# A change to a kernel

A Trainium2 kernel in raw Bass. Each change is traced through the code before it is run; then its result is given, and at the end why.

## The inputs

From the reference program:

~~~python
D_MODEL = 1024
BATCH = 1
SEQ = 1024
DEPTH = 1
HEAD_DIM = 64
A_HEADS = 8
B_HEADS = 8
IDX_HEADS = 8
IDX_DIM = 64
DILATED_PATTERNS = ((128, 1), (512, 4), (2048, 16))
TOPK_MAX = 256
D_A = A_HEADS * HEAD_DIM
D_B = B_HEADS * HEAD_DIM
D_FF = ((8 * D_MODEL + 767) // 768) * 256
ROPE_THETA = 10000.0
RMS_EPS = 1e-6
BLOCK = 128
ATTN_SCALE = HEAD_DIM ** -0.5
IDX_SCALE = (IDX_DIM ** -0.5) * (IDX_HEADS ** -0.5)
IN_SPLITS = (D_A, D_A, D_A, D_B, HEAD_DIM, HEAD_DIM, IDX_HEADS * IDX_DIM, IDX_DIM, IDX_HEADS, D_MODEL, D_MODEL)
IN_OFFSETS = tuple(int(o) for o in np.cumsum(IN_SPLITS)[:-1])
D_IN = int(sum(IN_SPLITS))
MLA_HEADS = 4
MLA_NOPE = 128
MLA_ROPE = 64
MLA_V = 128
Q_LORA = D_MODEL // 4
KV_LORA = D_MODEL // 8
MLA_QK = MLA_NOPE + MLA_ROPE
MLA_WIDTH = MLA_HEADS * MLA_V
DIFF_HEADS = 4
DIFF_D = 64
DIFF_V = 2 * DIFF_D
DIFF_QK_WIDTH = DIFF_HEADS * 2 * DIFF_D
DIFF_WIDTH = DIFF_HEADS * DIFF_V
MIX_WIDTH = MLA_WIDTH + DIFF_WIDTH
D_FF_2 = 4 * D_MODEL
def setup_inputs(seed=0):
    out = dict(first_inputs(seed))
    for name, value in second_inputs(seed + 1).items():
        if name != "x":
            out[name + "_2"] = value
    return out
def setup_inputs(seed=0):
    import zlib
    import numpy as np
    out = dict(_drawn_inputs(seed))
    spreads = {}
    factors = {'norm_mix': 4.861,
     'norm_ffn': 2.951,
     'attn_norm_w_2': 2.816,
     'q_a_norm_w_2': 8.0,
     'kv_a_norm_w_2': 8.0,
     'mla_q_norm_w_2': 8.0,
     'mla_k_norm_w_2': 8.0,
     'diff_q_norm_w_2': 5.674,
     'diff_k_norm_w_2': 6.226,
     'diff_out_norm_w_2': 41.178,
     'mlp_norm_w_2': 9.195}
    for name, (base, spread) in spreads.items():
        noise = np.random.default_rng([zlib.crc32(name.encode()), seed]).standard_normal(out[name].shape)
        drawn = base * np.exp(spread * noise) if base else spread * noise
        out[name] = __import__('jax').numpy.asarray(drawn.astype(out[name].dtype))
    for name, factor in factors.items():
        out[name] = (out[name] * factor).astype(out[name].dtype)
    return out
~~~

## The kernel

This version passes the check below. Parts that the changes do not touch are left out, as marked.

~~~python
from contextlib import ExitStack
import math
import numpy as np
import concourse.bass as bass
from concourse import mybir
F32 = mybir.dt.float32
F32R = mybir.dt.float32r
I32 = mybir.dt.int32
ACT = mybir.ActivationFunctionType
ALU = mybir.AluOpType
AX = mybir.AxisListType
P = 128
T = 1024
D = 1024
QT = T // P
DC = D // P
HALF = 512
CH = P * DC
HD = 64
# ... lines 20 to 23 left out
ATTN_SCALE = HD ** -0.5
# ... lines 25 to 28 left out
MASKED = -1e30
UNREACHABLE = -3e38
# ... lines 31 to 33 left out
GAINS = {"mix": (0, 8), "ffn": (8, 8), "final": (16, 8), "attn2": (24, 8), "mlp2": (32, 8), "q_a": (40, 2),
         "kv_a": (42, 1), "mq_n": (43, 1), "mq_r": (44, 1), "mk_n": (45, 1), "mk_r": (46, 1), "dq": (47, 1),
         "dk": (48, 1), "dout": (49, 1), "both": (50, 8)}
def shape_constants():
# ... lines 38 to 42 left out
    cos_t = np.concatenate([cos, cos, cos, cos], 0)
    sin_t = np.concatenate([-sin, sin, -sin, sin], 0)
    dist = np.arange(P)[:, None] + 896 - np.arange(T)[None, :]
    count = ((dist <= 128).astype(int) + ((dist % 4 == 0) & (dist <= 512)) + (dist % 16 == 0)) * (dist >= 0)
    abias = np.where(count > 0, np.log(np.maximum(count, 1)) / ATTN_SCALE, MASKED).astype(f)
    causal = np.where(np.arange(P)[None, :] > np.arange(P)[:, None], UNREACHABLE, 0.0).astype(f)
# ... lines 49 to 53 left out
    blocks = np.kron(np.eye(2), np.ones((64, 64))).astype(f)
    return {"cos_t": cos_t, "sin_t": sin_t, "abias": abias, "causal": causal, "onehot": onehot,
            "ident": np.eye(P, dtype=f), "blocks": blocks}
class Signal:
    def __init__(self, sem, known):
        self.sem, self.known, self.count = sem, known, 0
    def mark(self, *key, by=1):
        self.count += by
        self.known[key] = self.count
        return self.sem, by
    def at(self, *key):
        return self.sem, self.known.get(key, 1) if self.known is not None else 1
    def loop(self, *key, total):
        self.known[key] = self.count
# ... lines 68 to 75 left out
def _emit(nc, ctx, known, a):
    base0 = (nc.sbuf_base + 63) // 64 * 64
    def at(name, offset, shape, dt=F32):
        return nc.alloc_sbuf_tensor_at(name, shape, dt, offset=base0 + offset)
    K = 1024
    G1, G2, WB, M0, X0, R0 = 0, 64 * K, 128 * K, 152 * K, 152 * K + 7424, 184 * K + 7424
    g1h, g1l = at("g1_hi", G1, [P, DC, T], F32R), at("g1_lo", G1 + 32 * K, [P, DC, T], F32R)
# ... lines 83 to 87 left out
    ident = at("ident_sb", M0 + 4096, [P, P])
    ones = at("ones_sb", M0 + 4608, [P, P])
    blocks = at("blocks_sb", M0 + 5120, [P, P])
    causal = at("causal_sb", M0 + 5632, [P, P])
    gains = at("gains", M0 + 6144, [P, 58])
    eps_c = at("eps_c", M0 + 6400, [P, 1])
    lam_v = at("lam_v", M0 + 6464, [HD, 8])
# ... lines 95 to 105 left out
    cosr, sinr = at("cos_r", R0, [P, T]), at("sin_r", R0 + 4 * K, [P, T])
    rot1, rot2 = at("rot1", R0 + 8 * K, [P, T]), at("rot2", R0 + 12 * K, [P, T])
    qab = [at(f"qa{s}", G2 + 4 * K * s, [P, T]) for s in range(2)]
    kab = [at(f"ka{s}", G2 + 8 * K + 4 * K * s, [P, T]) for s in range(2)]
    vab = [at(f"va{s}", G2 + 16 * K + 4 * K * s, [P, QT, P]) for s in range(2)]
    kib = at("ki_b", G2 + 8 * K, [P, T])
    qbb = [at(f"qb{c}", G2 + 4 * K * c, [P, T]) for c in range(4)]
    kbb = at("kb_b", G2 + 16 * K, [P, T])
    vbb = at("vb_b", G2 + 20 * K, [P, QT, HD])
    prob = [at(f"prob{s}", G2 + 24 * K + 8 * K * s, [P, 2, T]) for s in range(2)]
    rel = [at(f"rel{s}", G2 + 24 * K + 4 * K * s, [P, T]) for s in range(2)]
    wif = at("wi_f", G2 + 32 * K, [P, T])
    pt = [at(f"pt{s}", G2 + 40 * K + 2 * K * s, [P, HALF]) for s in range(3)]
# ... lines 119 to 135 stand in the diff
    nb = {k: {"sq": [at(f"sq_{k}{s}", o + 4 * K * s, [P, T]) for s in range(2)],
              "ss": at(f"ss_{k}", o + 8 * K, [P, T]), "rt": at(f"rt_{k}", o + 12 * K, [P, T])} for k, o in NB.items()}
    nb["f"] = {"sq": [at(f"sq_f{s}", G1 + 24 * K + 4 * K * s, [P, T]) for s in range(2)],
               "ss": at("ss_f", G1 + 56 * K, [P, T]), "rt": at("rt_f", G1 + 60 * K, [P, T])}
    r_fin, dvraw = nb["f"]["rt"], at("dv_raw", G1 + 52 * K, [P, T])
    tg, tsil, tact = at("t_g", R0, [P, T]), at("t_silu", R0 + 4 * K, [P, T]), at("t_act", R0 + 8 * K, [P, T])
    dprob = [[at(f"dprob{s}{m}", G1 + 16 * K * s + 8 * K * m, [P, 2, T]) for m in range(2)] for s in range(2)]
    dqb = [at(f"dq{s}", G1 + 32 * K + 4 * K * s, [P, T]) for s in range(2)]
    dkb = [at(f"dk{s}", G1 + 40 * K + 4 * K * s, [P, T]) for s in range(2)]
    dvb = [at(f"dv{s}", G1 + 48 * K + 4 * K * s, [P, QT, P]) for s in range(2)]
    dpt = [at(f"dpt{s}", G1 + 56 * K + 2 * K * s, [P, HALF]) for s in range(3)]
# ... lines 147 to 185 left out
    big = [ctx.enter_context(nc.psum_tensor(f"big{s}", [P, T], F32)) for s in range(2)]
    tbank = [ctx.enter_context(nc.psum_tensor(f"tbank{s}", [P, HALF], F32)) for s in range(2)]
    obank = [ctx.enter_context(nc.psum_tensor(f"obank{s}", [P, HALF], F32)) for s in range(2)]
    def dram(name, shape):
        return nc.dram_tensor(name, shape, F32, kind="Internal").ap()
    x_spill = dram("x_spill", [DC, P, T])
# ... lines 192 to 195 left out
    def sig(name):
        return Signal(ctx.enter_context(nc.semaphore(name)), known.setdefault(name, {}))
    w_in_dma = [sig(f"w_loaded{s}") for s in range(2)]
    s_whi, s_wlo = sig("w_hi_done"), sig("w_lo_done")
    s_big = sig("big_done")
    s_rel = sig("big_released")
    s_arel = sig("big_read_act")
    s_tb, s_te = sig("tbank_done"), sig("tbank_read")
# ... lines 204 to 210 stand in the diff
    s_bl = [sig(f"bias_loaded{s}") for s in range(2)]
    s_gsp = [sig(f"gate_spilled{s}") for s in range(2)]
    s_gl = [sig(f"gate_loaded{s}") for s in range(2)]
    s_dup = sig("key_duplicated")
    s_tabl = sig("tables_loaded")
    s_out = [sig(f"out_stored{s}") for s in range(2)]
    s_nh, s_sq = sig("norm_hi"), sig("norm_square")
    s_nl = sig("norm_lo")
# ... lines 219 to 230 left out
    s_mm, s_msq = sig("max_prepared"), sig("head_squares")
# ... lines 232 to 303 left out
    for n, (f0, fn) in enumerate(groups2):
        for f in range(fn):
            std(f"up2_{f0 + f}", a["w_up_2"][0], P * (f0 + f))
        for j in range(DC):
# ... lines 308 to 317 stand in the diff
    add("rope", "qi1")
    add("kiwi")
    add("lam")
# ... lines 321 to 336 left out
            counts += [(P * (i + 1) / 960 + 0.2, "count", bit, i, tiles) for i in tiles]
# ... lines 338 to 384 left out
    def attend(units, filler, late, before=None):
# ... lines 386 to 455 left out
    for tiles, after in zip(batches[1:], ranks[1:]):
# ... lines 457 to 581 left out
    def step_of(s):
# ... lines 583 to 591 left out
        tiles, cols_ = (2 * g, 2 * g + 1), slice(2 * P * g, 2 * P * g + 2 * P)
# ... lines 593 to 663 left out
    def ss_of(key):
        return {"kv_a": sskv, "q_a": ssq}.get(key) or nb_of(key)["ss"]
    def root_of(key):
        if {"ffn": "mlp1", "mlp2": "mlp2"}.get(key) in BLOCKED:
            return crow[1]
        return nb_of(key)["rt"]
    def r_of(key):
        return {"kv_a": rkv, "final": r_fin}.get(key, r_rep)
    def load_bias(sp, h):
# ... lines 673 to 678 stand in the diff
            return chunk_of(x[0], x[1:])
        return None if (stage, *x) in begun else chunk_of(stage, x)
    pair = {}
    block = ctx.enter_context(nc.Block())
    @block.tensor
    def _(pe):
# ... lines 685 to 690 left out
        def take(key, by):
            b = 1 - job["bank"] if job and job["bank"] is not None else (0 if used[0] <= used[1] else 1)
            if holder[b] is not None:
                last, reader = holder[b]
                pe.wait_ge(*reader.at(*last))
            holder[b] = (key, by)
            finished(b)
            pair[key] = b
            return big[b]
# ... lines 700 to 726 left out
        def weight_job(name, key, m, terms, by=s_rel, end=True):
# ... lines 728 to 740 left out
        def full_product(key, by, terms, ready=None):
# ... lines 742 to 749 left out
        def sum_of_squares(key):
            pe.wait_ge(*s_ss.at(key, DC - 2))
            full_product(("ss", key), s_arel, [(ones[:, :], ss_of(key)[:, :]), (ones[:, :], nb_of(key)["sq"][(DC - 1) % 2][:, :])],
                         ready=s_sq.at(key, DC - 1))
        def to_tokens(name, src, r0, m, ready, per_bank):
            pe.wait_ge(*ready)
            for b in range(QT // per_bank):
                if tn[0] >= 2:
                    pe.wait_ge(s_te.sem, tn[0] - 1)
                for q in range(per_bank):
                    i = per_bank * b + q
                    ins = pe.transpose(tbank[tn[0] % 2][:, m * q:m * q + m], src[r0:r0 + m, P * i:P * i + P],
# ... lines 762 to 768 stand in the diff
            if tag not in seen:
                seen.add(tag)
                for w in waits:
                    pe.wait_ge(*w)
        for stage, *x in S:
            if stage == "biasrow":
# ... lines 775 to 781 stand in the diff
                    ins.then_inc(*s_big.mark("br", h, q))
            elif stage == "lam":
                pe.wait_ge(*s_mm.at("lamp"))
                out = take(("lam",), s_arel)
                pe.matmul(out[:, 0:2], ones[0:HD, :], lam_v[:, 4:6], start=True, stop=True).then_inc(*s_big.mark("lam"))
# ... lines 787 to 795 stand in the diff
                n = {"q_a": 2, "kv_a": 1}.get(key, DC)
                if key in ("ffn", "mlp2"):
                    if {"ffn": "mlp1", "mlp2": "mlp2"}[key] not in BLOCKED:
# ... lines 799 to 801 left out
                full_product(("ss", key), s_rel if key == "attn2" else s_arel, [(ones[:, :], ss_of(key)[:, :])])
            elif stage in ("rope", "lin"):
                name, = x
                norm = "mix" if name[:2] in ("qi", "va", "qa", "ka", "qb") else "attn2"
                gh, gl = (g1h, g1l) if norm == "mix" else (g2h, g2l)
                first = name in ("qi0", "dv0")
                weight_job(name, (name,), P, chunk_terms(gh, gl, ready=(lambda k: s_nl.at(norm, k)) if first else None),
# ... lines 809 to 941 left out
            elif stage in BLOCKED:
# ... lines 943 to 977 left out
                for gi, (f0, fn) in enumerate(groups1 if one else groups2):
                    gh, gl = down_buffers(stage, gi)
                    w1 = first_down(stage) + DC * gi
                    b1 = s_big.loop(stage, "down", gi, total=DC)
# ... lines 982 to 1000 left out
            elif stage in ("mlp1", "mlp2"):
# ... lines 1002 to 1007 left out
                for gi, (f0, fn) in enumerate(groups):
# ... lines 1009 to 1022 left out
                    b1 = s_big.loop(stage, "down", gi, total=n_down)
# ... lines 1024 to 1073 left out
    def _(act):
# ... lines 1075 to 1083 left out
        def norm(key, j, xj, ready, gain, dest, free=(), scale=1.0):
            act.wait_ge(*ready)
            for f in free:
                act.wait_ge(*f)
            g = GAINS[gain][0] + j
            n = nb_of(key)
            last = key in ("ffn", "mlp2") and j == DC - 1
            for part in ("square", "hi") if last else ("hi", "square"):
                if part == "hi" and dest is not None:
                    act.activation(dest, xj, ACT.Copy, scale=gains[:, g:g + 1]).then_inc(*s_nh.mark(key, j))
                if part == "square":
                    if j >= 2:
                        act.wait_ge(*s_ss.at(key, j - 2))
                    act.activation(n["sq"][j % 2][:, :], xj, ACT.Square, scale=scale).then_inc(*s_sq.mark(key, j))
        def weight_hi(stage, q, n):
# ... lines 1099 to 1106 left out
            act.activation(ah[q][:, :], az[q][:, :] if src is None else src, ACT.Copy).then_inc(*s_ah.mark(stage, q, n))
        def read_bank(key, dest, width, free=()):
# ... lines 1109 to 1114 left out
            act.activation(dest, src, ACT.Copy).then_inc(*s_te.mark(*key))
            tn[0] += 1
        def root(key, mean, dest, free=(), final=None):
            final = dest if final is None else final
# ... lines 1119 to 1124 left out
            act.activation(dest, big[pair[key]][:, :], ACT.Ln, scale=mean, bias=eps_c[:, :]).then_inc(*s_arel.mark(*key))
            act.wait_ge(*s_arel.at(*key))
            act.activation(final, dest, ACT.Exp, scale=-0.5).then_inc(*s_r.mark(*key))
# ... lines 1128 to 1130 left out
        def take_out(key, rows):
# ... lines 1132 to 1137 left out
            act.activation(zb[0:rows, :], big[pair[key]][0:rows, :], ACT.Copy).then_inc(*s_arel.mark(*key))
            swap_log.append(key)
        exps, scales = [], []
        def scale_next():
# ... lines 1142 to 1144 left out
            for lane, i, m in lanes(st, 0):
                p, c = st["prob"][0][n % 2][:, lane, 0:keys(st, i)], 4 * (n % 2) + 2 * lane
                act.activation(p, p, ACT.Copy, scale=rc[:, c:c + 1]).then_inc(*s_nrm.mark(s, lane))
# ... lines 1148 to 1152 left out
        act.wait_ge(*s_mm.at("ones"))
        for stage, *x in S:
# ... lines 1155 to 1166 left out
            if stage == "gate":
# ... lines 1168 to 1174 left out
                act.activation(gst(j)[:, :], big[pair[(name,)]][:, :], ACT.Copy).then_inc(*s_arel.mark(name))
            elif stage == "lin" and x[0][:2] == "va":
                name, = x
                act.wait_ge(*s_big.at(name))
                if name != "va0":
                    act.wait_ge(*s_tb.at("t", f"va{int(name[2:]) - 1}", 1))
# ... lines 1181 to 1188 stand in the diff
            elif stage == "xin":
                j, = x
# ... lines 1191 to 1199 stand in the diff
                act.activation(u[:, :], t[:, :], ACT.Ln, scale=1 / D, bias=eps_c[:, :]).then_inc(*s_arel.mark("ln", "attn2"))
                act.wait_ge(*s_arel.at("ln", "attn2"))
                act.activation(u[:, :], u[:, :], ACT.Exp, scale=-0.5).then_inc(*s_r.mark("ss", "attn2"))
            elif stage == "ss":
                key, = x
                root(("ss", key), {"q_a": 1 / 256, "kv_a": 1 / 128}.get(key, 1 / D), root_of(key)[:, :],
                     [s_rel.at("kr"), s_hn.at("do", 3)] if key == "q_a" else [], final=r_of(key)[:, :])
# ... lines 1207 to 1218 left out
            elif stage == "idx":
                c, = x
                for hh in range(2):
                    for i in range(2, QT):
# ... lines 1223 to 1227 left out
                        act.activation(rel[rn[0] % 2][:, 0:n], big[pair[key]][:, 0:n], ACT.Relu).then_inc(*s_arel.mark(*key))
# ... lines 1229 to 1253 left out
            elif stage == "ysplit":
                act.wait_ge(*s_oe.at(b_steps[-1]))
                for j in range(DC):
                    act.activation(g2h[:, j, :], ya[:, j, :] if j < 4 else yb[:, j - 4, :], ACT.Copy).then_inc(*s_yh.mark(j))
            elif stage == "y2split":
# ... lines 1259 to 1262 left out
                act.activation(g1h[:, j, :], ym[:, j, :] if j < 4 else yd[:, j - 4, :], ACT.Copy).then_inc(*s_yh.mark("y2", j))
            elif stage == "up":
# ... lines 1265 to 1269 left out
                act.activation(g1h[:, j, :], ta[:, :], ACT.Copy).then_inc(*s_mgh.mark("m", j))
            elif stage in blocked_outs:
# ... lines 1272 to 1275 left out
                def square():
                    if j >= 2:
                        act.wait_ge(*s_ss.at(key, j - 2))
                    act.activation(nb_of(key)["sq"][j % 2][:, :], xres[:, j, :], ACT.Square).then_inc(*s_sq.mark(key, j))
                def half_hi(q, at_j, part):
                    gc = GAINS[key][0] + at_j
                    act.activation(bh[q][:, at_j % 4, :], xres[:, at_j, part], ACT.Copy,
                                   scale=gains[:, gc:gc + 1]).then_inc(*s_bh.mark(stage, q, at_j % 4))
# ... lines 1284 to 1389 left out
            elif stage in ("mlp1", "mlp2"):
# ... lines 1391 to 1393 left out
                for gi, (f0, fn) in enumerate(groups1 if one else groups2):
# ... lines 1395 to 1419 left out
                    b1 = s_big.base(stage, "down", gi)
# ... lines 1421 to 1477 left out
            elif stage == "mn3":
# ... lines 1479 to 1488 left out
                act.activation(hi[h % 2][:, :], z[h % 2][:, :], ACT.Copy).then_inc(*s_mhi.mark(which, h))
# ... lines 1490 to 1499 left out
    def _(dve):
        def step(ins, *key):
            ins.then_inc(*s_dv.mark(*key))
            dve.wait_ge(s_dv.sem, s_dv.count)
        rot_log = []
        on = [0]
        def rope(key, z, rows, ready):
# ... lines 1507 to 1515 left out
            dve.tensor_tensor(rot1[0:rows, :], z[0:rows, :], cosr[0:rows, :], ALU.mult).then_inc(*s_cos.mark(*key))
        def norm_lo(key, j, xj, gain, hi, lo):
            g = GAINS[gain][0] + j
            dve.wait_ge(*s_nh.at(key, j))
            dve.scalar_tensor_tensor(out=lo, in0=xj, scalar=gains[:, g:g + 1], in1=hi.bitcast(F32), op0=ALU.mult,
                                     op1=ALU.subtract).then_inc(*s_nl.mark(key, j))
        def block_operands(stage, key, j):
            jj = j % 4
            gain = lambda at_j: gains[:, GAINS[key][0] + at_j:GAINS[key][0] + at_j + 1]
            def half_lo(q, at_j, part):
                dve.wait_ge(*s_bh.at(stage, q, at_j % 4))
                dve.scalar_tensor_tensor(out=bl[q][:, at_j % 4, :], in0=xres[:, at_j, part], scalar=gain(at_j),
                                         in1=bh[q][:, at_j % 4, :].bitcast(F32), op0=ALU.mult,
                                         op1=ALU.subtract).then_inc(*s_blo.mark(stage, q))
            if j < 4:
                dve.tensor_tensor(bz[T1][:, jj, :], xres[:, j, 0:HALF], xres[:, j, HALF:T],
                                  ALU.subtract).then_inc(*s_bf.mark(stage, T1, jj))
                half_lo(B11, j, slice(0, HALF))
            else:
# ... lines 1535 to 1539 left out
                dve.tensor_tensor(bl[T1][:, jj, :], bz[T1][:, jj, :], bh[T1][:, jj, :].bitcast(F32),
                                  ALU.subtract).then_inc(*s_blo.mark(stage, T1))
                half_lo(B21, j, slice(0, HALF))
            if j == DC - 1:
                for n in range(4):
                    half_lo(B22, 4 + n, slice(HALF, T))
                for q, at_j in ((T4, 4), (T3, 0)):
                    for n in range(4):
                        dve.scalar_tensor_tensor(out=bz[q][:, n, :], in0=xres[:, at_j + n, 0:HALF], scalar=gain(at_j + n),
                                                 in1=bz[T2][:, n, :], op0=ALU.mult,
                                                 op1=ALU.subtract).then_inc(*s_bf.mark(stage, q))
# ... lines 1551 to 1556 left out
        dve.memset(eps_c[:, :], EPS).then_inc(*s_mm.mark("ones"))
        dve.wait_ge(*s_cst[0].at())
        dve.wait_ge(*s_mm.at("ones"))
        for stage, *x in S:
            if stage == "biasrow":
                h, = x
                if h == 0:
                    dve.tensor_copy(ohr[:, :], oh[:, :])
                    for n in range(4):
                        ins = dve.tensor_scalar(tabf[:, 2 * n:2 * n + 2], ones[0:HD, 0:2], tab[:, n:n + 1], 1.0 / ATTN_SCALE, ALU.mult, ALU.mult)
                    step(ins, "tf")
                    step(dve.tensor_copy(tabh[:, :], tabf[:, :]), "th")
# ... lines 1569 to 1576 stand in the diff
                step(dve.tensor_scalar(gains[:, g:g + 1], gains[:, g:g + 1], 1.0 - LAM_INIT, None, ALU.mult), "gain")
                g, ga, gb = (GAINS[n][0] for n in ("both", "final", "attn2"))
                step(dve.tensor_tensor(gains[:, g:g + DC], gains[:, ga:ga + DC], gains[:, gb:gb + DC], ALU.mult), "gains")
                dve.tensor_tensor(lam_v[:, 4:6], lam_v[:, 0:4:2], lam_v[:, 1:4:2], ALU.mult).then_inc(*s_mm.mark("lamp"))
                dve.wait_ge(*s_arel.at("lam"))
                dve.scalar_tensor_tensor(out=lam_e[:, 2:3], in0=lam_e[:, 1:2], scalar=LAM_INIT, in1=lam_e[:, 0:1],
                                         op0=ALU.subtract, op1=ALU.subtract).then_inc(*s_fin.mark("lam"))
            elif stage == "xin":
                j, = x
# ... lines 1586 to 1598 stand in the diff
                if key == "final":
                    dve.wait_ge(*s_r.at("ss", key))
                    step(dve.tensor_tensor(t[:, :], r_fin[:, :], r_fin[:, :], ALU.mult), "r_fin squared")
                elif key == "attn2":
                    dve.wait_ge(*s_big.at("ss", key))
                    dve.tensor_tensor(t[:, :], big[pair[("ss", key)]][:, :], t[:, :], ALU.mult).then_inc(*s_rel.mark("ss", key))
# ... lines 1605 to 1608 left out
            elif stage == "tables":
                if x[0] == "b1":
                    dve.wait_ge(*s_tabl.at(x[0]))
# ... lines 1612 to 1627 left out
            elif stage == "lin" and x[0][:2] != "va":
# ... lines 1629 to 1639 left out
                if name == "dv0":
                    dve.wait_ge(*s_big.at("dv0"))
                    dve.tensor_copy(dvraw[:, :], big[pair[("dv0",)]][:, :]).then_inc(*s_rel.mark("dv0"))
# ... lines 1643 to 1653 left out
            elif stage == "krope":
                scaled(("kr",), krz[:, :], big[pair[("kr",)]][:, :], r_rep[:, :], s_sq.at("q_a", 1), s_nl.at("q_a", 1))
                dve.wait_ge(*s_rel.at("kr"))
                dve.wait_ge(*s_tabl.at("b2"))
# ... lines 1658 to 1676 left out
            elif stage == "idx":
                c, = x
                dve.wait_ge(*s_te.at("t", "wi", 0))
                for hh in range(2):
                    for i in range(2, QT):
# ... lines 1682 to 1686 left out
                        dve.wait_ge(*s_arel.at(*key))
# ... lines 1688 to 1719 left out
                        dve.wait_ge(*s_tk.at("count", bit, tiles[-1]))
# ... lines 1721 to 1844 left out
            elif stage in BLOCKED:
# ... lines 1846 to 1858 left out
                def add(m, what, dest, one_, other, *waits, op=ALU.add):
                    for w in waits:
                        dve.wait_ge(*w)
                    if isinstance(other, int):
                        dve.wait_ge(s_st.sem, st0 + 7 * m + other + 1)
                    dve.tensor_tensor(dest, one_, banks[other] if isinstance(other, int) else other, op).then_inc(*s_dr.mark(stage, m, what))
# ... lines 1865 to 1879 left out
                for m in range(NJ):
                    final = m == NJ - 1
# ... lines 1882 to 1932 left out
            elif stage in ("mlp1", "mlp2"):
                one = stage == "mlp1"
                for gi, (f0, fn) in enumerate(groups1 if one else groups2):
# ... lines 1936 to 1961 left out
                    b1 = s_big.base(stage, "down", gi)
# ... lines 1963 to 2022 left out
            elif stage == "mn3" and x[0] == "k":
                h = x[1]
                dve.wait_ge(*s_mhi.at("k", "rope", h))
                dve.tensor_tensor(rkl[h % 2][:, :], rkz[h % 2][:, :], rk[h % 2][:, :].bitcast(F32), ALU.subtract).then_inc(*s_mlk.mark("k", h))
                dve.wait_ge(*s_mhi.at("k", h))
                dve.tensor_tensor(knl[h % 2][:, :], kz[h % 2][:, :], knh[h % 2][:, :].bitcast(F32), ALU.subtract).then_inc(*s_mlk.mark("kr", h))
            elif stage == "yout":
# ... lines 2030 to 2033 left out
                dve.tensor_copy(yst[j % 2][:, :, :].rearrange("p i m -> p (i m)"), big[pair[("yout", j)]][:, :]).then_inc(*s_rel.mark("yout", j))
    @block.gpsimd
    def _(pool):
        def split(w):
# ... lines 2038 to 2041 left out
            pool.tensor_tensor(w_lo[s][:, :], w_raw[s][:, :], w_hi[s][:, :].bitcast(F32), ALU.subtract).then_inc(*s_wlo.mark(w))
# ... lines 2043 to 2047 left out
        def weight_lo(stage, n, q):
# ... lines 2049 to 2053 left out
            pool.tensor_tensor(al[q][:, :], az[q][:, :] if src is None else src, ah[q][:, :].bitcast(F32),
                               ALU.subtract).then_inc(*s_al.mark(stage, n, q))
# ... lines 2056 to 2073 left out
        def add_squares(key, j):
# ... lines 2075 to 2077 left out
            pool.wait_ge(*s_sq.at(key, j))
# ... lines 2079 to 2085 left out
        def rope_add(key, dest, rows, free):
            pool.wait_ge(*s_swap.at(*key))
            if by_pool(key):
                pool.wait_ge(s_rot.sem, s_rot.count)
            if by_pool(key):
                pool.tensor_tensor(rot1[0:rows, :], zb[0:rows, :], cosr[0:rows, :], ALU.mult).then_inc(*s_cosp.mark(*key))
            pool.wait_ge(*cos_of(key).at(*key))
            pool.tensor_tensor(rot2[0:rows, :], rot2[0:rows, :], sinr[0:rows, :], ALU.mult).then_inc(*s_sin.mark(*key))
# ... lines 2094 to 2097 left out
        for stage, *x in S:
            if weights_at(stage, x) and in_turn(W[weights_at(stage, x)] + 1):
                split(W[weights_at(stage, x)] + 1)
# ... lines 2101 to 2106 stand in the diff
                pool.wait_ge(*s_arel.at(name))
                pool.tensor_tensor(z[:, :], z[:, :], r_rep[:, :], ALU.mult).then_inc(*s_gt.mark(name))
            elif stage == "rope":
                name, = x
# ... lines 2111 to 2121 left out
            elif stage == "mn3" and x[0] == "q":
# ... lines 2123 to 2125 left out
                pool.wait_ge(s_wlo.sem, s_wlo.count)
                pool.tensor_tensor(qrl[r, :], qrt[r, :], rq[h % 2][r, :].bitcast(F32), ALU.subtract).then_inc(*s_mlq.mark("rope", h))
                pool.wait_ge(*s_mhi.at("q", h))
                pool.wait_ge(*s_mlq.at("rope", h))
                pool.tensor_tensor(qnl[h % 2][:, :], qz[h % 2][:, :], qnh[h % 2][:, :].bitcast(F32), ALU.subtract).then_inc(*s_mlq.mark("q", h))
            elif stage == "up":
                j, = x
                pool.wait_ge(*s_mgh.at("m", j))
                pool.tensor_tensor(g1l[:, j, :], ta[:, :], g1h[:, j, :].bitcast(F32), ALU.subtract).then_inc(*s_mgl.mark("m", j))
# ... lines 2135 to 2163 left out
            elif stage in ("mlp1", "mlp2"):
                one = stage == "mlp1"
                for gi, (f0, fn) in enumerate(groups1 if one else groups2):
# ... lines 2167 to 2174 left out
                    with pool.Fori(0, n_up // 2, 1) as i:
                        for u in range(2):
                            sl = (w0 + u + 1) % 2
                            pool.wait_ge(s_whi.sem, i * 2 + (w0 + u + 2))
                            pool.tensor_tensor(w_lo[sl][:, :], w_raw[sl][:, :], w_hi[sl][:, :].bitcast(F32),
                                               ALU.subtract).then_inc(s_wlo.sem, 1)
# ... lines 2181 to 2183 left out
                            elif one:
                                pool.wait_ge(s_mgh.sem, i + (h0 + 1))
                                pool.tensor_tensor(g1l[:, i, :], tact[:, :], g1h[:, i, :].bitcast(F32),
                                                   ALU.subtract).then_inc(s_mgl.sem, 1)
                            else:
                                pool.wait_ge(s_mgh.sem, i * 2 + (h0 + u + 1))
                                pool.tensor_tensor(g1l[:, i * 2 + u, :], tact[:, :], g1h[:, i * 2 + u, :].bitcast(F32),
                                                   ALU.subtract).then_inc(s_mgl.sem, 1)
# ... lines 2192 to 2198 left out
                    else:
                        s_wlo.count += DC
                        with pool.Fori(0, DC // 2, 1) as i:
                            for u in range(2):
                                sl = (w0 + u + 1) % 2
                                pool.wait_ge(s_whi.sem, i * 2 + (w1 + u + 2))
                                pool.tensor_tensor(w_lo[sl][:, :], w_raw[sl][:, :], w_hi[sl][:, :].bitcast(F32),
                                                   ALU.subtract).then_inc(s_wlo.sem, 1)
    @block.sync
    def _(sp):
        def load(w):
            if w >= NW:
                return
            if w >= 2:
                sp.wait_ge(s_wlo.sem, w - 1)
            w_in_dma[w % 2].known[("before", w)] = w_in_dma[w % 2].count
            for dst, src in pieces[order[w]](w % 2):
                sp.dma_start(dst, src).then_inc(*w_in_dma[w % 2].mark(w, by=16))
        def column(name, col, rows, src, n=1, done=s_cst[3]):
            sp.dma_start(gains[rows[0]:rows[1], col:col + n], src, allow_slow_non_contiguous=True).then_inc(*done.mark(by=16))
# ... lines 2219 to 2226 left out
                e = b + 32 if b % HD == 0 else b - 32
                sp.dma_start(rot2[b:b + 32, :], z[e:e + 32, :]).then_inc(*s_swap.mark(*key, by=16))
            swap_log.append(key)
# ... lines 2230 to 2262 stand in the diff
            if stage == "rope":
                swap((x[0],), zb, P, s_arel.at(x[0]))
            elif stage in ("kiwi", "kbvb"):
                swap((stage,), zb, HD, s_arel.at(stage))
            elif stage == "krope":
                swap(("kr",), krz, P, s_rel.at("kr"))
            elif stage == "uqr":
                for pr in range(2):
# ... lines 2271 to 2283 stand in the diff
                    sp.dma_start(b_spill[h].rearrange("(p m) -> p m", p=P),
                                 bass.AP(b_row.tensor, 2 * T * h, [[0, P], [1, 2 * T]])).then_inc(*s_brep.mark(h, by=16))
            elif stage in ("kiwi", "kbvb"):
# ... lines 2287 to 2289 left out
            elif stage == "gate":
                j, = x
                sp.wait_ge(*s_gt.at(chunk_of(stage, x)))
# ... lines 2293 to 2300 stand in the diff
                    sp.dma_start(sgab[n][:, :], g_spill[DC * n]).then_inc(*s_gl[n].mark(0, by=16))
                sp.dma_start(xres[:, :, :], x_spill.rearrange("j p t -> p j t")).then_inc(*s_xres.mark("out", by=16))
            elif stage == "up":
# ... lines 2304 to 2430 left out
def kernel(**inputs):
# ... lines 2432 to 2435 left out
    known = {}
# ... lines 2437 to 2443 left out
~~~

## The check

Each version is built for the chip and then run in the instruction-level simulator with its race detector on. The run must end, and the outputs must be finite and agree with the reference within bounds. A version can fail by a data race, a semaphore race, a deadlock, NaN or inf, wrong values, a read of memory that it has not written, or a refusal by the build. The simulator fills memory that was never written with NaN and refuses most reads of bytes that still belong to an earlier tile.

## Change 1, to the kernel above

~~~diff
--- before.py
+++ after.py
@@ -119,17 +119,17 @@
     acc_at = [sum(P * (j + 1) for j in range(i)) for i in range(QT + 1)]
     acc = at("idx_acc", G2 + 46 * K, [P, acc_at[QT]])
     xt = [at(f"xt{s}", G2 + 16 * K + 4 * K * s, [P, QT, P]) for s in range(DC)]
-    xs = [at(f"xs{s}", G2 + 4 * K * s, [P, T]) for s in range(3)]
+    xs = [at(f"xs{s}", G2 + 4 * K * s, [P, T]) for s in range(4)]
     tally_a = at("tally_a", X0 + 16 * K, [P, T])
     zb = at("rope_in", X0 + 20 * K, [P, T])
     gst_b = [at(f"gst_b{s}", R0 + 4 * K * s, [P, T]) for s in range(2)]
     abias = at("abias_sb", X0 + 24 * K, [P, T])
     vf = at("v_f", X0 + 28 * K, [P, T])
-    oh = at("onehot_sb", G1, [HD, 2 * T])
-    ohr = at("onehot_r", G1 + 8 * K, [HD, 2 * T], F32R)
+    oh = at("onehot_sb", WB + 8 * K, [HD, 2 * T])
+    ohr = at("onehot_r", WB + 16 * K, [HD, 2 * T], F32R)
     brow = [at(f"brow{s}", o, [1, 2 * T]) for s, o in enumerate((G2 + 48 * K, G2 + 56 * K, R0 + 8 * K, X0 + 16 * K))]
-    tabf, tabh = at("tab_full", G1 + 32 * K, [HD, 8]), at("tab_hi", G1 + 34 * K, [HD, 8], F32R)
-    tabr = at("tab_parts", G1 + 36 * K, [HD, 8], F32R)
+    tabf, tabh = at("tab_full", M0 + 7296, [HD, 8]), at("tab_hi", M0 + 7328, [HD, 8], F32R)
+    tabr = at("tab_parts", M0 + 7360, [HD, 8], F32R)
     sgab = [at("sg_a", R0 + 8 * K, [P, T]), at("sg_b", R0 + 12 * K, [P, T])]
     ta, tb = at("t_a", R0, [P, T]), at("t_b", R0 + 4 * K, [P, T])
     NB = {"x": X0, "r": R0, "y": X0 + 16 * K}
@@ -204,7 +204,8 @@
     s_oe = sig("obank_read")
     s_cst = [sig(f"const{n}") for n in range(4)]
     s_xl = [sig(f"x_loaded{s}") for s in range(DC)]
-    s_xsp = [sig(f"x_spilled{s}") for s in range(3)]
+    s_xsp = [sig(f"x_spilled{s}") for s in range(4)]
+    s_xc = sig("x_copied")
     s_sp = [sig(f"spilled{s}") for s in range(2)]
     s_bsp = [sig(f"bias_spilled{s}") for s in range(4)]
     s_brep = sig("bias_replicated")
@@ -308,10 +309,10 @@
             std(f"down2_{n}_{j}", a["w_down_2"][0], P * j, P * f0, P * fn)
     S = []
     add = lambda *x: S.append(x)
-    for h in range(4):
-        add("biasrow", h)
     for j in range(DC):
         add("xin", j)
+        if j in (0, 1, 3, 4):
+            add("biasrow", (0, 1, 3, 4).index(j))
     add("rope", "qi0")
     add("ss", "mix")
     add("tables", "b1")
@@ -673,6 +674,10 @@
         sp.wait_ge(*s_brep.at(3))
         rows = b_spill[h][127:127 + P * (2 * T - 1)].rearrange("(p m) -> p m", p=P)
         sp.dma_start(dbias[h % 2][:, :], rows[:, 0:SPAN]).then_inc(*s_bl[h % 2].mark(h, by=16))
+    def x_banks(j):
+        if j % 3 == 2:
+            return [big[pair[("xin", j)]][:, HALF * h:HALF * h + HALF] for h in range(2)]
+        return [b[:, :] for b in (tbank, obank)[j % 3]]
     begun = {tuple(x) for stage, *x in S if stage == "begin"}
     def weights_at(stage, x):
         if stage == "begin":
@@ -762,7 +767,7 @@
                                        ident[r0:r0 + m, r0:r0 + m])
                 ins.then_inc(*s_tb.mark("t", name, b))
                 tn[0] += 1
-        pe.wait_ge(*s_cst[0].at())
+        pe.wait_ge(*s_cst[1].at())
         pe.wait_ge(*s_mm.at("ones"))
         seen = set()
         def once(tag, *waits):
@@ -775,7 +780,7 @@
                 h, = x
                 pe.wait_ge(*s_mm.at("tabr"))
                 for q in range(2):
-                    out = take(("br", h, q), s_arel if q else s_rel)
+                    out = take(("br", h, q), s_arel)
                     for b in range(2):
                         ins = pe.matmul(out[0:2, HALF * b:HALF * b + HALF], tabr[:, 2 * h:2 * h + 2],
                                         ohr[:, T * q + HALF * b:T * q + HALF * b + HALF], start=True, stop=True)
@@ -787,9 +792,12 @@
             elif stage == "xin":
                 j, = x
                 pe.wait_ge(*s_xl[j].at("xin", j))
-                out = take(("xin", j), s_rel)
+                if j >= 3:
+                    pe.wait_ge(*s_nl.at("mix", j - 3))
+                if j % 3 == 2:
+                    take(("xin", j), s_nl)
                 for i in range(QT):
-                    ins = pe.transpose(out[:, P * i:P * i + P], xt[j][:, i, :], ident[:, :])
+                    ins = pe.transpose(x_banks(j)[i // 4][:, P * (i % 4):P * (i % 4) + P], xt[j][:, i, :], ident[:, :])
                 ins.then_inc(*s_big.mark("xin", j))
             elif stage == "ss":
                 key, = x
@@ -1181,8 +1189,9 @@
                 act.activation(vf[:, :], big[pair[(name,)]][:, :], ACT.Copy).then_inc(*s_arel.mark(name))
             if stage == "biasrow":
                 h, = x
-                act.wait_ge(*s_big.at("br", h, 1))
-                act.activation(brow[h][:, T:2 * T], big[pair[("br", h, 1)]][0:1, :], ACT.Copy).then_inc(*s_arel.mark("br", h, 1))
+                for q in range(2):
+                    act.wait_ge(*s_big.at("br", h, q))
+                    act.activation(brow[h][:, T * q:T * q + T], big[pair[("br", h, q)]][0:1, :], ACT.Copy).then_inc(*s_arel.mark("br", h, q))
             elif stage == "lam":
                 act.wait_ge(*s_big.at("lam"))
                 act.activation(lam_e[:, 0:2], big[pair[("lam",)]][:, 0:2], ACT.Exp).then_inc(*s_arel.mark("lam"))
@@ -1191,9 +1200,9 @@
                 if j == 0:
                     act.wait_ge(*s_cst[1].at())
                 if j == DC // 2:
+                    act.wait_ge(*s_mm.at("tabr"))
                     split(0)
-                norm("mix", j, xs[j % 3][:, :], s_rel.at("xin", j), "mix", g1h[:, j, :],
-                     [s_big.at("br", 3, 1)] if j == 0 else [])
+                norm("mix", j, xs[j % 4][:, :], s_xc.at("xin", j), "mix", g1h[:, j, :])
             elif stage == "ss" and x[0] == "attn2":
                 t, u = nb["r"]["sq"]
                 act.wait_ge(*s_rel.at("ss", "attn2"))
@@ -1569,8 +1578,6 @@
                     dve.tensor_copy(tabr[0:32, :], tabf[0:32, :])
                     dve.tensor_tensor(tabr[32:HD, :], tabf[32:HD, :], tabh[32:HD, :].bitcast(F32),
                                       ALU.subtract).then_inc(*s_mm.mark("tabr"))
-                dve.wait_ge(*s_big.at("br", h, 0))
-                dve.tensor_copy(brow[h][:, 0:T], big[pair[("br", h, 0)]][0:1, :]).then_inc(*s_rel.mark("br", h, 0))
             elif stage == "lam":
                 dve.wait_ge(*s_cst[3].at())
                 g = GAINS["dout"][0]
@@ -1586,13 +1593,21 @@
                 if j == 0:
                     dve.wait_ge(*s_cst[1].at())
                 dve.wait_ge(*s_big.at("xin", j))
-                if j >= 3:
-                    dve.wait_ge(*s_xsp[(j - 3) % 3].at("xin", j - 3))
-                    dve.wait_ge(*s_sq.at("mix", j - 3))
-                    dve.wait_ge(*s_nl.at("mix", j - 3))
-                dve.tensor_copy(xs[j % 3][:, :], big[pair[("xin", j)]][:, :]).then_inc(*s_rel.mark("xin", j))
+                if j >= 4:
+                    dve.wait_ge(*s_xsp[j % 4].at("xin", j - 4))
+                    dve.wait_ge(*s_sq.at("mix", j - 4))
+                for h in range(2):
+                    ins = dve.tensor_copy(xs[j % 4][:, HALF * h:HALF * h + HALF], x_banks(j)[h])
+                ins.then_inc(*s_xc.mark("xin", j))
                 for i in ([j - 1] if j else []) + ([j] if j == DC - 1 else []):
-                    norm_lo("mix", i, xs[i % 3][:, :], "mix", g1h[:, i, :], g1l[:, i, :])
+                    dve.wait_ge(*s_nh.at("mix", i))
+                    g = GAINS["mix"][0] + i
+                    for h in range(2):
+                        cols_ = slice(HALF * h, HALF * h + HALF)
+                        ins = dve.scalar_tensor_tensor(out=g1l[:, i, cols_], in0=x_banks(i)[h], scalar=gains[:, g:g + 1],
+                                                       in1=g1h[:, i, cols_].bitcast(F32), op0=ALU.mult, op1=ALU.subtract)
+                    ins.then_inc(*s_nl.mark("mix", i))
+                    s_nl.known[("xin", i)] = s_nl.count
             elif stage == "ss":
                 key, = x
                 t, u = nb["r"]["sq"]
@@ -2101,6 +2116,7 @@
             if stage == "xin":
                 add_squares("mix", x[0])
                 if x[0] == DC // 2:
+                    pool.wait_ge(*s_big.at("br", 3, 1))
                     split(0)
             elif stage == "gate" or (stage == "lin" and x[0][:2] == "va"):
                 z, name = (gst(x[0]) if stage == "gate" else vf), chunk_of(stage, x)
@@ -2230,33 +2246,34 @@
         def x_tile(j):
             sp.dma_start(xt[j][:, :, :], a["x"][0].rearrange("(i p) d -> p i d", p=P)[:, :, P * j:P * j + P]).then_inc(
                 *s_xl[j].mark("xin", j, by=16))
-        sp.dma_start(ident[:, :], a["ident"]).then_inc(*s_cst[0].mark(by=16))
+        sp.dma_start(ident[:, :], a["ident"]).then_inc(*s_cst[1].mark(by=16))
         for r in (0, 32):
             sp.dma_start(oh[r:r + 32, :], a["onehot"]).then_inc(*s_cst[0].mark(by=16))
             sp.dma_start(tab[r:r + 32, :], a["rel_bias_2"]).then_inc(*s_cst[0].mark(by=16))
         column("mix", GAINS["mix"][0], (0, P), a["norm_mix"][0].rearrange("(j p) -> p j", p=P), DC, s_cst[1])
         for j in range(DC):
             x_tile(j)
-        load(0)
-        load(1)
-        for n, v in enumerate(("lambda_q1_2", "lambda_k1_2", "lambda_q2_2", "lambda_k2_2")):
-            sp.dma_start(lam_v[:, n:n + 1], a[v].rearrange("a d -> d a"), allow_slow_non_contiguous=True).then_inc(*s_cst[3].mark(by=16))
-        for name, v in (("ffn", "norm_ffn"), ("final", "norm_final"), ("attn2", "attn_norm_w_2"),
-                        ("mlp2", "mlp_norm_w_2"), ("q_a", "q_a_norm_w_2"), ("kv_a", "kv_a_norm_w_2"), ("dout", "diff_out_norm_w_2")):
-            vec = a[v] if len(a[v].shape) == 1 else a[v][0]
-            column(name, GAINS[name][0], (0, P), vec.rearrange("(j p) -> p j", p=P), GAINS[name][1])
-        for q, v in (("q", "mla_q_norm_w_2"), ("k", "mla_k_norm_w_2")):
-            vec = a[v][0].rearrange("(p j) -> p j", j=1)
-            column("", GAINS[f"m{q}_n"][0], (0, P), vec[0:P, :])
-            for r in (0, HD):
-                column("", GAINS[f"m{q}_r"][0], (r, r + HD), vec[P:P + HD, :])
-            v = f"diff_{q}_norm_w_2"
-            for r in (0, HD):
-                column("", GAINS[f"d{q}"][0], (r, r + HD), a[v][0].rearrange("(p j) -> p j", j=1))
-        for t, n in ((cosr, "cos_t"), (sinr, "sin_t")):
-            sp.dma_start(t[:, :], a[n]).then_inc(*s_tabl.mark("b1", by=16))
-        for t, n in ((abias, "abias"), (causal, "causal"), (blocks, "blocks")):
-            sp.dma_start(t[:, :], a[n]).then_inc(*s_cst[2].mark(by=16))
+            if j == DC // 2:
+                load(0)
+        def late_constants():
+            for t, n in ((cosr, "cos_t"), (sinr, "sin_t")):
+                sp.dma_start(t[:, :], a[n]).then_inc(*s_tabl.mark("b1", by=16))
+            for n, v in enumerate(("lambda_q1_2", "lambda_k1_2", "lambda_q2_2", "lambda_k2_2")):
+                sp.dma_start(lam_v[:, n:n + 1], a[v].rearrange("a d -> d a"), allow_slow_non_contiguous=True).then_inc(*s_cst[3].mark(by=16))
+            for name, v in (("ffn", "norm_ffn"), ("final", "norm_final"), ("attn2", "attn_norm_w_2"),
+                            ("mlp2", "mlp_norm_w_2"), ("q_a", "q_a_norm_w_2"), ("kv_a", "kv_a_norm_w_2"), ("dout", "diff_out_norm_w_2")):
+                vec = a[v] if len(a[v].shape) == 1 else a[v][0]
+                column(name, GAINS[name][0], (0, P), vec.rearrange("(j p) -> p j", p=P), GAINS[name][1])
+            for q, v in (("q", "mla_q_norm_w_2"), ("k", "mla_k_norm_w_2")):
+                vec = a[v][0].rearrange("(p j) -> p j", j=1)
+                column("", GAINS[f"m{q}_n"][0], (0, P), vec[0:P, :])
+                for r in (0, HD):
+                    column("", GAINS[f"m{q}_r"][0], (r, r + HD), vec[P:P + HD, :])
+                v = f"diff_{q}_norm_w_2"
+                for r in (0, HD):
+                    column("", GAINS[f"d{q}"][0], (r, r + HD), a[v][0].rearrange("(p j) -> p j", j=1))
+            for t, n in ((abias, "abias"), (causal, "causal"), (blocks, "blocks")):
+                sp.dma_start(t[:, :], a[n]).then_inc(*s_cst[2].mark(by=16))
         for stage, *x in S:
             if weights_at(stage, x) and in_turn(W[weights_at(stage, x)] + 2):
                 load(W[weights_at(stage, x)] + 2)
@@ -2271,13 +2288,15 @@
                     swap(("uqr", pr), krz, P, s_rel.at("uqr", pr))
             if stage == "biasrow":
                 h, = x
-                sp.wait_ge(*s_rel.at("br", h, 0))
                 sp.wait_ge(*s_arel.at("br", h, 1))
                 sp.dma_start(b_row[h].rearrange("(p m) -> p m", p=1), brow[h][:, :]).then_inc(*s_bsp[h].mark(h, by=16))
             elif stage == "xin":
                 j, = x
-                sp.wait_ge(*s_rel.at("xin", j))
-                sp.dma_start(x_spill[j], xs[j % 3][:, :]).then_inc(*s_xsp[j % 3].mark("xin", j, by=16))
+                sp.wait_ge(*s_xc.at("xin", j))
+                sp.dma_start(x_spill[j], xs[j % 4][:, :]).then_inc(*s_xsp[j % 4].mark("xin", j, by=16))
+                if j == DC - 1:
+                    load(1)
+                    late_constants()
             elif stage == "wi_t":
                 for h in range(4):
                     sp.wait_ge(*s_bsp[h].at(h))
@@ -2293,8 +2312,8 @@
                 sp.dma_start(g_spill[j], gst(j)[:, :]).then_inc(*s_gsp[j % 2].mark(j, by=16))
             elif stage == "ysplit":
                 sp.wait_ge(*s_yl.at(DC - 1))
-                for n in range(3):
-                    sp.wait_ge(*s_xsp[(DC - 3 + n) % 3].at("xin", DC - 3 + n))
+                for n in range(4):
+                    sp.wait_ge(*s_xsp[n].at("xin", DC - 4 + n))
                 for n in range(2):
                     sp.wait_ge(*s_gsp[n].at(2 * DC - 2 + n))
                 for n in range(2):
~~~

### Trace

1. The diff, hunk by hunk.
- Buffers: `xs` grows to four tiles (G2 to G2+16K). `oh`/`ohr` move to WB+8K and WB+16K. `tabf`/`tabh`/`tabr` move to M0+7296, 7328, 7360.
- Semaphores: `s_xsp` gets four entries; `s_xc` is new.
- Stage order: xin0, br0, xin1, br1, xin2, xin3, br2, xin4, br3, xin5, xin6, xin7.
- `x_banks(j)`: j%3 picks tbank pair, obank pair or a `big`.
- PE: first wait becomes `s_cst[1]`; both bias halves use `s_arel`; xin waits `s_nl` of j-3.
- ACT: copies both bias halves; waits `tabr` before `split(0)`; norm reads `xs[j % 4]` after `s_xc`.
- DVE: bias copy removed; xin copies by halves; the low part reads PSUM and marks `s_nl`.
- Pool: waits `br 3 1` before `split(0)`.
- SP: `ident` on `s_cst[1]`; `load(0)` after tile 4; `load(1)` and the constants after xin7; spills use four slots.

2. Space. `xs[3]` covers G2+12K to G2+16K and `xt[0]` starts at G2+16K, so they only touch. `oh` is 2T*4 = 8192 bytes, WB+8K to WB+16K; `ohr` runs to WB+24K = M0. Three [64, 8] tables take 32 bytes each: 7296 to 7392, below X0 at M0+7424. The small tiles of lines 95 to 105 are left out, so their ends cannot be compared.

3. Could the weight buffers overwrite the one-hot table? Their addresses are left out; six 4 KiB tiles would fill the 24 KiB of WB. `oh` is read only by DVE's `tensor_copy(ohr, oh)`, ahead of the `tabr` mark, with completed `step` instructions between. ACT waits `s_mm.at("tabr")` before `split(0)`. `ohr` is read by PE up to `br 3 1`, and Pool waits that mark before its `split(0)`. Later splits follow on the same queues. If raw, high and low tiles lie in that order, each write has its wait; `load(0)` then touches only the first 8 KiB.

4. Do those waits close a cycle? PE's br3 needs xin4, which needs `s_nl` of mix 1, written in DVE's stage xin2, plus a free `big`, released by ACT's br2 or by `s_nl` of xin 2. ACT reaches xin4 after br2, waits `tabr` (DVE's br0) and the load, and there needs `s_ss` of mix 2. Pool has added square 4 before waiting for br3. No wait that br3 depends on points forward, so Pool resumes after br3.

5. PSUM banks by trip. xin0 goes to tbank, xin1 to obank, xin2 to a `big` through `take`, xin3 to tbank after `s_nl` of mix 0. DVE emits that mark in stage xin1, which needs xin1 of PE, already issued. xin4 waits mix 1 (DVE stage xin2), xin5 waits mix 2, xin7 waits mix 4 (DVE stage xin5). The mark comes after both the copy and the low-part reads of the bank on the one DVE queue, which the Trainium skill's PSUM page calls strict FIFO. A PE write therefore cannot meet a DVE read in these banks.

6. The `big` pair is shared with the bias rows. `take(("xin", j), s_nl)` stores key ("xin", j), and a later take waits `s_nl.at("xin", j)`; DVE sets `s_nl.known[("xin", i)] = s_nl.count` just after its mark. Does br2 wait for something behind it? If it draws xin2's bank it needs mix 2, done in DVE stage xin3, which needs PE's xin3, earlier in S. It ends. ACT marks both halves of a bias row on `s_arel`, matching `take(("br", h, q), s_arel)`; each `big` spans two whole banks, so an ACT read of one and a DVE read of the other do not share a bank.

7. What about the first later use of tbank and obank, where `to_tokens` does not wait for `tn[0] < 2`? xin6 leaves tbank and xin7 leaves obank in use. PE's `qi0` has `ready=(lambda k: s_nl.at(norm, k))` over the chunks, so PE has seen the last low part before then. That ready wait closes it.

8. Reuse of `xs`. For j = 4 DVE waits `s_xsp[0]` of xin 0 and `s_sq` of mix 0; for j = 7, slot 3 of xin 3. ACT's order for "mix" is hi, then square, so the square covers both reads. DVE no longer reads `xs` for the low part. SP's spill of xin 0 precedes its br0 wait, and SP's br3 comes after xin4 in the same order as ACT. At ysplit SP waits slots 0 to 3 for xin 4 to 7, which match j%4.

9. `xs[3]` newly covers `kab[1]` and `qbb[3]`. Their writers and any `free` waits of theirs are in left-out lines, as they were for slots 0 to 2. Nothing printed shows a missing wait; this remains open.

10. Operands and values. The low part has one PSUM input (`x_banks`), an SBUF `in1`, a [P,1] gain and an SBUF output; the VectorE rule of at most one PSUM tensor input holds. The transposes yield [128, 128] slices inside a 512-column bank. x in PSUM equals x in `xs`, so hi plus lo gives the same product. DVE's `x_banks` reads `pair`, filled by the PE body earlier in tracing.

11. Constants. `s_cst[1]` carries two DMAs, 32 in all, and `.at()` gives the last count, so PE has `ident`. `oh` and `tab` remain on `s_cst[0]`, which DVE waits for before making `tabr`; PE waits `tabr`. The late loads keep their `s_tabl`, `s_cst[2]`, `s_cst[3]` marks. SP reaches them after `s_xc` of xin 7, and no printed xin or biasrow line waits on them. `load(1)` still precedes SP's loop stage that loads chunk 2. Late gain columns are other columns than mix's 0 to 7.

12. Removed waits. ACT's `br 3 1` before norm 0 protected G1, where the tables no longer lie. DVE's `s_nl` wait on `xs` was its own mark, for the low-part read that no longer touches `xs`. SP's `s_rel` wait for br is covered by ACT's in-order second half under `s_arel`.

13. Forecast. The riskiest new access is the PE transpose into tbank or obank while DVE may still read it; `pe.wait_ge(*s_nl.at("mix", j - 3))` closes it. The remaining doubt is the hidden reuse of G2+12K and the hidden small tiles near M0+7296. No printed line leads to a failure, so a pass is expected.

Verdict before the run: it passes the check (chance of passing: 79 in 100).

### Result

The version passed the check.

## Why change 1 passed

A near version failed with a data race:

~~~text
PsumBankConflict: PSUM bank conflict (core 0): Activation READ(big0) and the earlier DVE READ(big0) both use PSUM bank 0, partitions 0-31, and nothing orders them: the earlier instruction is DVE instruction #11 and engine Activation is only synchronized with DVE instructions through #10.
Prior Instruction I-14164 : DVE TensorCopy wait:S[big_done]>=3 out=[dt.float32@xs0_115_set:[[1024, 128], [1, 1024]]] in=[dt.float32@big0_set:[[1024, 128], [1, 1024]]]  update:S[x_copied]++1
[cut]
~~~

From that version to this one (the hunks that bear on the fault; 3 others are left out):

~~~diff
--- before.py
+++ after.py
@@ -1198,5 +1203,5 @@
                     act.wait_ge(*s_mm.at("tabr"))
                     split(0)
-                norm("mix", j, big[pair[("xin", j)]][:, :], s_big.at("xin", j), "mix", g1h[:, j, :])
+                norm("mix", j, xs[j % 4][:, :], s_xc.at("xin", j), "mix", g1h[:, j, :])
             elif stage == "ss" and x[0] == "attn2":
                 t, u = nb["r"]["sq"]
@@ -1591,7 +1596,17 @@
                 if j >= 4:
                     dve.wait_ge(*s_xsp[j % 4].at("xin", j - 4))
-                dve.tensor_copy(xs[j % 4][:, :], big[pair[("xin", j)]][:, :]).then_inc(*s_xc.mark("xin", j))
-                norm_lo("mix", j, big[pair[("xin", j)]][:, :], "mix", g1h[:, j, :], g1l[:, j, :])
-                s_nl.known[("xin", j)] = s_nl.count
+                    dve.wait_ge(*s_sq.at("mix", j - 4))
+                for h in range(2):
+                    ins = dve.tensor_copy(xs[j % 4][:, HALF * h:HALF * h + HALF], x_banks(j)[h])
+                ins.then_inc(*s_xc.mark("xin", j))
+                for i in ([j - 1] if j else []) + ([j] if j == DC - 1 else []):
+                    dve.wait_ge(*s_nh.at("mix", i))
+                    g = GAINS["mix"][0] + i
+                    for h in range(2):
+                        cols_ = slice(HALF * h, HALF * h + HALF)
+                        ins = dve.scalar_tensor_tensor(out=g1l[:, i, cols_], in0=x_banks(i)[h], scalar=gains[:, g:g + 1],
+                                                       in1=g1h[:, i, cols_].bitcast(F32), op0=ALU.mult, op1=ALU.subtract)
+                    ins.then_inc(*s_nl.mark("mix", i))
+                    s_nl.known[("xin", i)] = s_nl.count
             elif stage == "ss":
                 key, = x
~~~

The most delicate place is who reads x's PSUM bank. In the near version ACT's `norm` read `big[pair[("xin", j)]]` after `s_big.at("xin", j)`, the same mark that released DVE's `tensor_copy` of that bank. Nothing ordered the two readers, and the message names that pair: an Activation READ(big0) against a DVE READ(big0), the TensorCopy into `xs0`.

The passing version gives ACT `xs[j % 4][:, :]` after `s_xc.at("xin", j)`. ACT no longer touches x's bank in PSUM; DVE alone reads it, first the copy, then the low part. Within the xin and biasrow stages PE returns to a bank that held x only after `pe.wait_ge(*s_nl.at("mix", j - 3))`, or through `take` with the `s_nl` key, and DVE makes that mark after both kinds of read.

Since ACT now reads `xs`, its reuse must follow ACT's reads; the added `dve.wait_ge(*s_sq.at("mix", j - 4))` covers both, as the square is ACT's second read for "mix".

The rule is in the message and the PSUM skill page, which counts reads against reads on one bank and quadrant as a collision on the chip, with wrong data for the readers.

The trace in hindsight. The forecast was right. Steps 5 and 8 decided it: DVE's reads precede the `s_nl` mark that PE awaits, and ACT reads `xs` behind `s_xc`, with spill and square awaited before reuse.

No printed line makes a step's conclusion false. Step 6's "an ACT read of one and a DVE read of the other do not share a bank" is true of two different `big` tiles; both engines also read one tile at different times, as `take` hands it from x to a bias row. What orders those is `take`'s wait and the next `s_big` mark.

Steps 2, 3 and 9 rested on left-out lines; the pass settles in the simulator their doubts about M0+7296, the weight tiles and G2+12K.

To carry over. When a second engine is to read a PSUM tile, check that its wait follows the first reader's mark and not only the producer's, since two reads of one bank and quadrant collide.
